# A change to a kernel

A Trainium2 kernel in raw Bass. Each change is traced through the code before it is run; then its result is given, and at the end why.

## The inputs

From the reference program:

~~~python
D_MODEL = 1024
BATCH = 1
SEQ = 512
DEPTH = 1
HEAD_DIM = 64
DSA_HEADS = 8
DSA_LATENT = 128
IDX_HEADS = 8
IDX_DIM = 32
DSA_TOPK_MAX = 256
NSA_HEADS = 8
NSA_KV_HEADS = 2
NSA_GROUP = NSA_HEADS // NSA_KV_HEADS
CMP_LEN = 32
CMP_STRIDE = 16
CMP_HIDDEN = 128
SLC_LEN = 64
SLC_TOPN = 16
WINDOW = 512
FORCE_BONUS = 1e6
Q_BLOCK = 128
D_FF = 4 * D_MODEL
RMS_EPS = 1e-6
NEG_INF = -1e30
WIDTH_A = DSA_HEADS * HEAD_DIM
WIDTH_B = NSA_HEADS * HEAD_DIM
NSA_KV_W = NSA_KV_HEADS * HEAD_DIM
COL_SIZES = (WIDTH_A, DSA_LATENT, IDX_HEADS * IDX_DIM, IDX_DIM, IDX_HEADS,
             WIDTH_B, 6 * NSA_KV_W, 3 * NSA_HEADS, 2 * D_MODEL)
D_IN = WIDTH_A + DSA_LATENT + IDX_HEADS * IDX_DIM + IDX_DIM + IDX_HEADS + WIDTH_B + 6 * NSA_KV_W + 3 * NSA_HEADS + 2 * D_MODEL
kernel_name = "hybrid_dsa_nsa_gated_block"
_drawn_inputs = setup_inputs
def setup_inputs(seed: int = 0) -> dict:
    key = jax.random.key(seed)
    ks = jax.random.split(key, 24)
    f32 = jnp.float32
    L, dh = DEPTH, HEAD_DIM
    def nrm(k, shape, scale):
        return jax.random.normal(k, shape, f32) * scale
    def gain(k, n):
        return 1.0 + 0.05 * jax.random.normal(k, (DEPTH, n), f32)
    return {
        "x": nrm(ks[0], (BATCH, SEQ, D_MODEL), 1.0),
        "g_mix": gain(ks[1], D_MODEL),
        "w_in": nrm(ks[2], (L, D_MODEL, D_IN), D_MODEL ** -0.5),
        "g_q_a": gain(ks[3], dh),
        "g_k_a": gain(ks[4], dh),
        "g_lat_a": gain(ks[5], DSA_LATENT),
        "w_uk_a": nrm(ks[6], (L, DSA_LATENT, dh), DSA_LATENT ** -0.5),
        "w_uv_a": nrm(ks[7], (L, DSA_LATENT, dh), DSA_LATENT ** -0.5),
        "g_q_b": gain(ks[8], dh),
        "g_kc_b": gain(ks[9], dh),
        "g_ks_b": gain(ks[10], dh),
        "g_kw_b": gain(ks[11], dh),
        "pe_cmp_b": nrm(ks[12], (L, CMP_LEN, dh), 0.1),
        "phi_k1_b": nrm(ks[13], (L, CMP_LEN * dh, CMP_HIDDEN), (CMP_LEN * dh) ** -0.5),
        "phi_k2_b": nrm(ks[14], (L, CMP_HIDDEN, dh), CMP_HIDDEN ** -0.5),
        "phi_v1_b": nrm(ks[15], (L, CMP_LEN * dh, CMP_HIDDEN), (CMP_LEN * dh) ** -0.5),
        "phi_v2_b": nrm(ks[16], (L, CMP_HIDDEN, dh), CMP_HIDDEN ** -0.5),
        "w_up_a": nrm(ks[17], (L, WIDTH_A, D_MODEL), WIDTH_A ** -0.5),
        "w_up_b": nrm(ks[18], (L, WIDTH_B, D_MODEL), WIDTH_B ** -0.5),
        "w_out": nrm(ks[19], (L, D_MODEL, D_MODEL), D_MODEL ** -0.5),
        "g_mlp": gain(ks[20], D_MODEL),
        "w_ff1": nrm(ks[21], (L, D_MODEL, D_FF), D_MODEL ** -0.5),
        "w_ff2": nrm(ks[22], (L, D_FF, D_MODEL), D_FF ** -0.5),
    }
def setup_inputs(seed=0):
    import zlib
    import numpy as np
    out = dict(_drawn_inputs(seed))
    spreads = {}
    factors = {'g_q_a': 5.941,
     'g_k_a': 7.701,
     'g_lat_a': 3.301,
     'g_q_b': 8.0,
     'g_kc_b': 23.464,
     'g_ks_b': 8.0,
     'g_kw_b': 8.0,
     'pe_cmp_b': 3.113}
    for name, (base, spread) in spreads.items():
        noise = np.random.default_rng([zlib.crc32(name.encode()), seed]).standard_normal(out[name].shape)
        drawn = base * np.exp(spread * noise) if base else spread * noise
        out[name] = __import__('jax').numpy.asarray(drawn.astype(out[name].dtype))
    for name, factor in factors.items():
        out[name] = (out[name] * factor).astype(out[name].dtype)
    return out
~~~

## The kernel

This version passes the check below. Parts that the changes do not touch are left out, as marked.

~~~python
from contextlib import ExitStack
import concourse.bass as bass
from concourse import mybir
F32 = mybir.dt.float32
F32R = mybir.dt.float32r
ALU = mybir.AluOpType
ACT = mybir.ActivationFunctionType
AX = mybir.AxisListType
P = 128
BANK = 512
SLC_LEN, SLC_TOPN, WINDOW, TOPK_MAX = 64, 16, 512, 256
CMP_LEN, CMP_STRIDE = 32, 16
EPS = 1e-6
# ... lines 14 to 16 left out
S, D, DH, LAT = 512, 1024, 64, 128
H, KH, IH, ID = 8, 2, 8, 32
G = H // KH
WA = WB = H * DH
KVW = KH * DH
FF, HID = 4 * D, 128
TT, KT = S // P, D // P
# ... lines 24 to 30 left out
SLOT = 1024
SLOTS = 4
AHEAD = SLOTS - 1
PARTS = 2
# ... lines 35 to 63 left out
               [0, 1, 1, 0, 0, 0, 0, 0], [1, 1, 0, 0, 0, 1, 0, 0], [0, 0, 0, 0, 0, 0, 0, 0])
TAIL = 1
CMP_AT = 20
# ... lines 67 to 73 stand in the diff
        self.uses = [0] * 8
        self.at = {}
    def use(self, key, bank):
        self.uses[bank] += 1
        self.at[key] = (bank, self.uses[bank])
    def __getitem__(self, key):
        return self.at[key]
def hybrid_layer(nc, xT, x, panels_w, gains_w, small_w, phi1_w, out):
    NCMP = (S - CMP_LEN) // CMP_STRIDE + 1
    CP = NCMP + 1
# ... lines 84 to 90 left out
    first = {}
    for p, panel in enumerate(panels):
        first.setdefault(panel[0], p)
    OUT0, FF1, FF2 = first["w_out"], first["w_ff1"], first["w_ff2"]
    NFF = FF // P
# ... lines 96 to 111 left out
    SLC, WIN, DSA = range(3)
# ... lines 113 to 115 left out
    PROBS = T_LAG + 1
    TAKEN_AT = H + PV_LAG
    RELUS = 4
# ... lines 119 to 166 left out
        for _ in range(min(n, until - next_atom)):
# ... lines 168 to 207 left out
        for _ in range(ready):
# ... lines 209 to 211 left out
        for _ in range(TOPK_ROUNDS[u // H][u % H] if u < NU else 0):
# ... lines 213 to 242 left out
            step("split", *half_split.pop(0))
        if parts:
            round_next()
# ... lines 246 to 256 stand in the diff
            bank.use((*prefix, i), 4 * s + i % 4)
    use_set(("proj", C_IDX), 0)
    use_set(("proj", C_KV1), 1)
    INDEX_HALVES = [(tt, half) for tt in range(1, TT) for half in range(2)]
    for i, what in enumerate(["c", "ki"] + INDEX_HALVES):
        bank.use(("T_idx", what), i % 4)
# ... lines 263 to 272 left out
    rings = {"S": (0, 1), "O": (2, 3), "PT": (4, 5), "tile": (6, 7)}
# ... lines 274 to 277 left out
    for kind, *a in script:
        if kind == "qk":
            use_ring("S", ("S", a[0]))
        elif kind in ("cmpS", "cmpPT", "cmpO", "kc", "kcT", "kwT", "qaT", "fac"):
            ti = max((unit_of_step[(kind, *a)] - TAKEN_AT - 1) // H, -1)
            bank.use((kind, *a), rings["O"][ti % 2])
# ... lines 284 to 286 left out
            use_ring("O", ("O", a[0] // 2))
        elif kind == "tile" and a[1] == 0:
# ... lines 289 to 302 stand in the diff
    rounded += [("qbT", tt, half) for tt in range(TT) for half in range(2) for _ in range(2)]
    rounded += [(kind, *a) for kind, *a in script if kind in ("kcT", "kwT", "qaT")
                for _ in range(1 if kind == "kcT" else 2)]
    QA_TURN = {(half, tt): n for n, (tt, half) in enumerate(QA_ORDER)}
    ROUNDED = {key: i + 1 for i, key in enumerate(rounded)}
    QUERIES = {key: n for n, key in enumerate(key for key in dict.fromkeys(rounded) if key[0] in ("qbT", "qaT"))}
    released = {}
    n_used = 0
    for c in range(len(PROJ)):
        for i in range(3):
            n_used += 1
            released[4 * c + i] = ("used", n_used)
        released[4 * c + 3] = ("full", ("proj", c, TT - 1))
    for t, tile in enumerate(tiles):
        for p in range(tile[3], last_panel[t] + 1):
            released[p] = ("full", ("tile", t))
# ... lines 319 to 328 stand in the diff
        def sem(name):
            return ctx.enter_context(nc.semaphore(name))
# ... lines 331 to 333 left out
        def place(name, shape, at, dt=F32):
            assert name not in names
            names.add(name)
            return nc.alloc_sbuf_tensor_at(name, shape, dt, offset=base + at)
        K = 1024
        stage = place("stage", [P, SLOTS, SLOT], 0)
        w_lo = place("w_lo", [P, SLOTS, SLOT], 0, F32R)
        w_hi = place("w_hi", [P, SLOTS, SLOT], 16 * K, F32R)
        hT_hi = place("hT_hi", [P, KT, S], 32 * K, F32R)
        hT_lo = place("hT_lo", [P, KT, S], 48 * K, F32R)
# ... lines 344 to 357 left out
        rstd_bc = place_small("rstd_bc", [P, S])
# ... lines 359 to 366 left out
        NORMS = {}
        at = 0
# ... lines 369 to 391 left out
        Z = small + 4 * K
# ... lines 393 to 439 left out
        merge = [[place(f"g{m}_{i}", [P, S], at) for i, at in enumerate(ats)] for m, ats in enumerate((
            [Z + k * K for k in (0, 2, 4, 6, 8, 10, 16, 18)],
            [Z + k * K for k in (20, 22, 57, 59, 61, 63)] + [small, small + 2 * K]))]
        oT_hi = [place(f"oT_hi{m}", [P, 4, S], Z + k * K, F32R) for m, k in enumerate((87, 32))]
        oT_lo = [place(f"oT_lo{m}", [P, 4, S], Z + k * K, F32R) for m, k in enumerate((47, 77))]
        mT_hi = place("mT_hi", [P, KT, S], Z + 32 * K, F32R)
# ... lines 446 to 459 stand in the diff
        ss_st = place("ss_st", [P, 2, S], Z + 118 * K, F32R)
        assert base + Z + 126 * K <= nc.sbuf_usable_end
        bank_full = [sem(f"bank_full{b}") for b in range(8)]
        bank_drained = [sem(f"bank_drained{b}") for b in range(8)]
        stage_loaded = [sem(f"stage_loaded{i}") for i in range(SLOTS)]
# ... lines 465 to 511 left out
        m_lo_done = sem("m_lo_done")
        x2_squared = sem("x2_squared")
# ... lines 514 to 519 stand in the diff
        s12_done = sem("s12_done")
        s34_done = sem("s34_done")
        form_hi = sem("form_hi")
        form_lo = sem("form_lo")
# ... lines 524 to 535 left out
        def chained(eng, semaphore):
            count = [0]
            def link(ins):
                count[0] += 1
                ins.then_inc(semaphore, 1)
                eng.wait_ge(semaphore, count[0])
            return link
        def wait_full(eng, key):
            b, n = bank[key]
            eng.wait_ge(bank_full[b], n)
            return psum[:, b, :]
        def wait_drained(eng, key):
            b, n = bank[key]
            eng.wait_ge(bank_drained[b], n)
        def drained(ins, key):
            ins.then_inc(bank_drained[bank[key][0]], 1)
# ... lines 552 to 562 left out
        def probT_of(u):
            _, tt, h = units[u]
# ... lines 565 to 574 left out
        def panel_part(p, part):
            n = size[p]
            if part is None:
                return slice(0, n), PARTS
            return slice(part * n // PARTS, (part + 1) * n // PARTS), 1
# ... lines 580 to 586 stand in the diff
            else:
# ... lines 588 to 603 stand in the diff
        def out_tile(m, tt):
            return (o_b[:, tt, :, :], tt) if m else (o_a[:, tt % 2, :, :], TT + tt)
        def gate_order(t):
            _, m, i = tiles[t][:3]
            return i if m else KT + i
        gates = gate_b[:, :, :].rearrange("p t (h b) -> p t h b", b=3)
        block = ctx.enter_context(nc.Block())
        @block.sync
        def _(sp):
            def load_panel(p):
                if p >= SLOTS:
                    wait_released(sp, p - SLOTS)
                src = panels_w[start_of[p]:start_of[p] + P * size[p]].rearrange("(q n) -> q n", q=P)
                sp.dma_start(stage[:, p % SLOTS, 0:size[p]], src).then_inc(stage_loaded[p % SLOTS], 16)
# ... lines 618 to 620 left out
            for k in range(KT):
                load_xT(k)
                p, part = divmod(k, 2)
                src = panels_w[start_of[p]:start_of[p] + P * size[p]].rearrange("(q n) -> q n", q=P)
                cols = slice(part * half, (part + 1) * half)
                sp.dma_start(stage[:, p, cols], src[:, cols]).then_inc(first_loaded[k], 16)
# ... lines 627 to 646 left out
        def _(pool):
            link = chained(pool, pool_chain)
# ... lines 649 to 700 left out
            for tt in range(TT):
# ... lines 702 to 704 left out
                nc.gpsimd.tensor_tensor(nrstd[:, cols], nrstd[:, cols], q_scale[:, :], ALU.mult).then_inc(qb_scaled, 1)
            wait_drained(pool, "rbc")
            for kind, *a in script:
# ... lines 708 to 722 left out
                elif kind == "inv":
                    ti, = a
                    br, tt, _ = units[ti * H]
# ... lines 726 to 732 left out
                    else:
                        nc.gpsimd.tensor_tensor(dst, inv, gates[:, tt, :, 1 + br, None].to_broadcast([P, H, DH]),
                                                ALU.mult).then_inc(fac_spread, 1)
                elif kind == "split" and a[0] in pool_panels:
                    p, part = a
                    cols, _ = panel_part(p, part)
                    pool.wait_ge(hi_done, PARTS * p + part + 1)
# ... lines 740 to 742 left out
                elif kind == "tile" and tiles[a[0]][0] == "gate" and a[1] == KT - 1:
                    _, m, i = tiles[a[0]][:3]
                    wait_drained(pool, ("tile", a[0]))
                    gi = merge[m][i][:, :]
                    nc.gpsimd.tensor_tensor(gi, gi, rstd_bc[:, :], ALU.mult).then_inc(gate_scaled, 1)
            for i in range(KT):
                pool.wait_ge(x2_squared, i + 1)
                if i:
                    pool.wait_ge(x2_added, i)
                    nc.gpsimd.tensor_tensor(sq2_sum[:, :], sq2_sum[:, :], sq2[:, i % 2, :], ALU.add)\
                        .then_inc(x2_added, 1)
                else:
# ... lines 755 to 761 stand in the diff
                    wait_full(pool, ("pair", n - 2, 3))
                if n == 1:
                    wait_full(pool, "ss")
                nc.gpsimd.tensor_tensor(s_sum[n % 2][:, 2, :], a11, a21, ALU.subtract).then_inc(s34_done, 1)
                pool.wait_ge(s12_done, 2 * n + 2)
                nc.gpsimd.tensor_tensor(s_sum[n % 2][:, 3, :], a12, s_sum[n % 2][:, 1, :], ALU.subtract)\
                    .then_inc(s34_done, 1)
        @block.scalar
        def _(se):
            link = chained(se, act_chain)
            def copy(dst, src, scale=1.0):
                return nc.scalar.activation(dst, src, ACT.Copy, scale=scale)
            def round_panel(p, part=None):
                if p < SLOTS:
                    se.wait_ge(first_loaded[PARTS * p + part], 16)
                else:
                    se.wait_ge(stage_loaded[p % SLOTS], 16 * (p // SLOTS))
                cols, count = panel_part(p, part)
                copy(hi_place(p)[:, cols], stage[:, p % SLOTS, cols]).then_inc(hi_done, count)
            def squares(name, src, dst):
                i, _ = NORMS[name]
# ... lines 783 to 785 left out
            def drain_rows(key, dst, n, tt):
                ps = wait_full(se, key)
                drained(copy(dst, ps[:, 0:n], xrstd[:, tt:tt + 1]), key)
# ... lines 789 to 791 left out
            def drain_T(key, dst, gain=None):
                ps = wait_full(se, key)
                scale = 1.0 if gain is None else gains[:, gain:gain + 1]
                drained(copy(dst, ps[:, 0:dst.shape[1]], scale), key)
            se.wait_ge(consts, 3)
            copy(spare[:, :], ones[:, :].bitcast(F32))
            def round_x(k):
                se.wait_ge(xT_loaded[k], 16)
                copy(hT_hi[:, k, :], xT_in[:, k, 0:S], xT_in[:, k, S:S + 1]).then_inc(h_hi_done, 1)
# ... lines 801 to 929 left out
            for kind, *a in script:
# ... lines 931 to 944 left out
                elif kind == "fac":
                    ti, = a
                    ps = wait_full(se, ("fac", ti))
                    drained(copy(fac[:, :, :], ps.rearrange("p (k t) -> p k t", k=4)), ("fac", ti))
# ... lines 949 to 958 left out
                elif kind == "oT_hi":
# ... lines 960 to 967 left out
                    copy(oT_hi[m][:, :, tt * P:(tt + 1) * P], src).then_inc(oT_hi_done, 1)
# ... lines 969 to 977 left out
                elif kind == "kcT":
                    ps = wait_full(se, ("kcT",))[:, 0:KH * CP].rearrange("p (g c) -> p g c", g=KH)
                    copy(kc_st[:, :, 0, :], ps, gains[:, R_KC:R_KC + 1]).then_inc(high_done, 1)
# ... lines 981 to 992 left out
                elif kind == "tile":
                    t, k = a
                    what, m, i, _, nk, _ = tiles[t]
                    if k == nk - 1 and what == "gate":
                        ps = wait_full(se, ("tile", t))
                        drained(copy(merge[m][i][:, :], ps), ("tile", t))
# ... lines 999 to 1001 left out
                        wait_drained(se, ("tile", t))
                        squares(f"qa{m}{i}", q, square_late[:, 0:2 * P])
# ... lines 1004 to 1017 stand in the diff
                wait_drained(se, ("ff1", f))
                nc.scalar.activation(act[:, f, :], act[:, f, :], ACT.Square).then_inc(squared, 1)
            def round_act(q):
                se.wait_ge(act_done, q + 1)
# ... lines 1022 to 1051 stand in the diff
                ps = wait_full(se, ("pair", n, 0))
                copy(prod1[:, :], ps[:, 0:S // 2]).then_inc(prod1_done, 1)
            def relu_pair(n):
                wait_drained(se, ("pair", n, 3))
                u = pair_out(n, slice(0, 4))
                nc.scalar.activation(u, u, ACT.Relu).then_inc(pair_relu, 1)
            def square_pair(n):
# ... lines 1059 to 1107 stand in the diff
                round_act(q)
        @block.vector
        def _(ve):
            link = chained(ve, dve_chain)
            tt_op = nc.vector.tensor_tensor
            def split_panel(p, part=None):
                cols, count = panel_part(p, part)
                first = PARTS * (p - paired_before(p))
                ve.wait_ge(hi_done, first + (PARTS if part is None else part + 1))
                tt_op(w_lo[:, p % SLOTS, cols], stage[:, p % SLOTS, cols], hi_place(p)[:, cols].bitcast(F32),
                      ALU.subtract)\
                    .then_inc(split_done, count)
# ... lines 1120 to 1138 left out
            first_part, _ = panel_part(0, 0)
            nc.vector.tensor_copy(w_hi[:, 0, first_part], stage[:, 0, first_part]).then_inc(hi_done, 1)
# ... lines 1141 to 1148 left out
            tt_op(c, c, r[:, :, None].to_broadcast([P, TT, LAT]), ALU.mult).then_inc(ev["cn"], 1)
# ... lines 1150 to 1289 left out
            for kind, *a in script:
# ... lines 1291 to 1362 left out
                elif kind == "cmp_soft":
# ... lines 1364 to 1373 left out
                    tt_op(e, e, m[:, :, None].to_broadcast([P, H, CP]), ALU.subtract).then_inc(cmp_soft_in, 1)
                elif kind == "cmp_norm":
# ... lines 1376 to 1383 left out
                    tt_op(e, e, cs[:, :, None].to_broadcast([P, H, CP]), ALU.mult).then_inc(cmp_p, 1)
                elif kind == "cmp_add":
                    tt, = a
                    ps = wait_full(ve, ("cmpO", tt)).rearrange("p (k t) -> p k t", k=4)
                    ins = tt_op(o_b[:, tt, :, :], o_b[:, tt, :, :], ps, ALU.add)
                    drained(ins, ("cmpO", tt))
                    wait_drained(ve, ("cmpO", tt))
                elif kind == "inv":
# ... lines 1392 to 1394 left out
                    nc.vector.reciprocal(row_inv[:, heads], row_sum[:, heads]).then_inc(inv_done, 1)
                elif kind == "close":
                    ti, = a
                    br, tt, _ = units[ti * H]
                    wait_drained(ve, ("fac", ti))
                    ps = wait_full(ve, ("O", ti)).rearrange("p (k t) -> p k t", k=4)
                    if br == WIN:
                        link(tt_op(ps, ps, fac[:, :, :], ALU.mult))
                        o = o_b[:, tt, :, :]
                        ins = tt_op(o, o, ps, ALU.add)
                    else:
# ... lines 1406 to 1408 left out
                        ins = tt_op(o, ps, fac[:, :, :], ALU.mult)
                    drained(ins, ("O", ti))
                    wait_drained(ve, ("O", ti))
                elif kind == "oT_low":
# ... lines 1413 to 1415 left out
                    tok = slice(tt * P, (tt + 1) * P)
# ... lines 1417 to 1420 left out
                elif kind == "mix":
                    t, = a
                    _, m, i = tiles[t][:3]
# ... lines 1424 to 1426 left out
                    drained(tt_op(gi, gi, ps, ALU.mult), ("tile", t))
                    wait_drained(ve, ("tile", t))
                    if m == 0:
                        tt_op(gi, gi, merge[1][i][:, :], ALU.add).then_inc(mixed, 1)
# ... lines 1431 to 1436 stand in the diff
                drained(tt_op(x2T[:, i, :], x2T[:, i, :], ps, ALU.add), ("out", i))
                if i < KT - 1:
                    split_panel(OUT0 + AHEAD + i)
                wait_drained(ve, ("out", i))
                ve.wait_ge(h_hi_done, KT + i + 1)
                nc.vector.scalar_tensor_tensor(out=hT_lo[:, i, :], in0=x2T[:, i, :],
# ... lines 1443 to 1449 stand in the diff
            def split_act(q):
# ... lines 1451 to 1469 stand in the diff
                tt_op(s[:, 0, :], a21, a22, ALU.add).then_inc(s12_done, 1)
                ve.wait_ge(s12_done, 2 * n + 1)
# ... lines 1472 to 1491 stand in the diff
                drained(tt_op(pair_out(n, slice(0, 1)), prod1[:, :], ps[:, second], ALU.add), ("pair", n, 0))
            def sum_67(n):
                ps = wait_full(ve, ("pair", n, 1))
                link(tt_op(pair_out(n, slice(1, 2)), prod1[:, :], ps[:, first], ALU.add))
                drained(tt_op(pair_out(n, slice(2, 3)), pair_out(n, slice(1, 2)), ps[:, second], ALU.add),
                        ("pair", n, 1))
# ... lines 1498 to 1504 stand in the diff
            def sum_34(n):
                ps = wait_full(ve, ("pair", n, 3))
# ... lines 1507 to 1531 stand in the diff
                    sum_34(n - 1)
                low_last(n)
                sum_12(n)
                if n + 1 < PAIRS:
                    sum_s12(n + 1)
                sum_67(n)
# ... lines 1538 to 1562 stand in the diff
            for b in Y_ORDER:
                ps = wait_full(ve, ("y", b))
                tt_op(x2T[:, b, :], x2T[:, b, :], ps, ALU.add).then_inc(y_done, 1)
        @block.tensor
        def _(te):
# ... lines 1568 to 1573 left out
            def full(ins, key):
                ins.then_inc(bank_full[bank[key][0]], 1)
            def product(dst, a_h, a_l, b_h, b_l, start, stop):
                mm(dst, a_h, b_h, start=start, stop=False)
                mm(dst, a_h, b_l, start=False, stop=False)
                return mm(dst, a_l, b_h, start=False, stop=stop)
            def transposes(key, blocks):
                dst = open_bank(key)
                for i, src in enumerate(blocks):
                    rows, cols = src.shape
                    last = nc.tensor.transpose(dst[0:cols, i * rows:(i + 1) * rows], src, ident[0:rows, 0:rows])
# ... lines 1585 to 1591 left out
            def first_k_tiles(n):
                dst = [open_bank(("proj", 0, tt))[:, 0:n] for tt in range(TT)]
                toks = [slice(tt * P, (tt + 1) * P) for tt in range(TT)]
                for k in range(2):
# ... lines 1596 to 1604 left out
                    for tt in range(TT):
                        last = mm(dst[tt], hT_hi[:, k, toks[tt]], w_lo[:, 0, cols], start=False, stop=False)
# ... lines 1607 to 1715 left out
            for kind, *a in script:
# ... lines 1717 to 1814 left out
                elif kind == "tile":
# ... lines 1816 to 1820 left out
                    if what == "qa":
                        n = 2 * P
                        tok = slice(i * P, (i + 1) * P)
                        for kk in (2 * k, 2 * k + 1):
# ... lines 1825 to 1827 left out
                            last = product(dst[:, 0:n], hT_hi[:, kk, tok], hT_lo[:, kk, tok],
                                           w_hi[:, q % SLOTS, cols], w_lo[:, q % SLOTS, cols],
                                           start=kk == 0, stop=kk == KT - 1)
                    else:
# ... lines 1832 to 1835 left out
                        last = product(dst, w_hi[:, p % SLOTS, cols], w_lo[:, p % SLOTS, cols], b_hi[:, k, :],
# ... lines 1837 to 1839 left out
            def in_turns(n):
                half = KT // 2
                return [(0, 0), (1, 0), (0, half), (1, half)] + [(i, k) for i in range(2, n) for k in (0, half)]
            for i, k0 in in_turns(KT):
                slot = (OUT0 + i) % SLOTS
                if k0 == 0:
                    wait_split(te, OUT0 + i)
                dst = open_bank(("out", i)) if k0 == 0 else psum[:, bank[("out", i)][0], :]
                for k in range(k0, k0 + KT // 2):
# ... lines 1849 to 1851 left out
                    last = product(dst, w_hi[:, slot, cols], w_lo[:, slot, cols], mT_hi[:, k, :], mT_lo[k][:, :],
# ... lines 1853 to 1855 left out
            def plain_part(f, k0):
                p = FF1 + f
                if k0 == 0:
                    wait_split(te, p)
                dst = open_bank(("ff1", f)) if k0 == 0 else psum[:, bank[("ff1", f)][0], :]
                for k in range(k0, k0 + KT // 2):
                    cols = k_place(k)
                    if f == 0:
                        te.wait_ge(h_lo_done, KT + k + 1)
                    last = product(dst, hi_place(p)[:, cols], w_lo[:, p % SLOTS, cols], hT_hi[:, k, :], hT_lo[:, k, :],
# ... lines 1866 to 1872 stand in the diff
                    dst = open_bank("ss")
                    for i in range(2):
                        last = mm(dst, ones[:, 0:1].to_broadcast([P, P]), ss_st[:, i, :], start=i == 0, stop=i == 1)
                    full(last, "ss")
            first, second = slice(0, S // 2), slice(S // 2, S)
# ... lines 1878 to 1913 stand in the diff
                te.wait_ge(a_lo_done, q + 1)
                for b in Y_ORDER:
                    dst = open_bank(("y", b)) if q == 0 else psum[:, b, :]
                    cols = slice(b * P, (b + 1) * P)
                    last = product(dst, hi_place(FF2 + q)[:, cols], w_lo[:, slot, cols], a_hi[:, q % SLOTS, :],
# ... lines 1919 to 1921 left out
                if q < NFF - 1:
                    last.then_inc(panel_used, 1)
# ... lines 1924 to 1930 left out
    for name, k0, k, c0, n in panel_list():
        cols = np.arange(c0, c0 + n)
# ... lines 1933 to 1957 left out
~~~

## The check

Each version is built for the chip and then run in the instruction-level simulator with its race detector on. The run must end, and the outputs must be finite and agree with the reference within bounds. A version can fail by a data race, a semaphore race, a deadlock, NaN or inf, wrong values, a read of memory that it has not written, or a refusal by the build. The simulator fills memory that was never written with NaN and refuses most reads of bytes that still belong to an earlier tile.

## Change 1, to the kernel above

~~~diff
--- before.py
+++ after.py
@@ -67,7 +67,7 @@
 QA_PLACES = 52, 53, 55, 56, 60, 62, 64, 68
 OB_PLACES, OA_PLACES = (70, 80, 81, 82), (85, 95, 96)
 WARM = 8
-PLAIN_FIRST, PLAIN_LAST = 4, 2
+PLAIN = 2
 GELU_IN, GELU_CUBE = 0.7978845608028654, 0.044715
 class Banks:
     def __init__(self):
@@ -246,11 +246,9 @@
     assert next_split == OUT0 + AHEAD
     FF1_BANKS = 7
     B_SS = 7
-    PAIRS = (NFF - PLAIN_FIRST - PLAIN_LAST) // 2
-    LAST = NFF - PLAIN_LAST
-    PLAIN = [*range(PLAIN_FIRST), *range(LAST, NFF)]
-    assert FF1 % SLOTS == 0 and PLAIN_FIRST == SLOTS and PLAIN_LAST == 2
-    Y_ORDER = [6, 7, 0, 1, 2, 3, 4, 5]
+    PAIRS = (NFF - PLAIN) // 2
+    assert FF1 % SLOTS == 0 and FF2 % SLOTS == 0 and PLAIN == 2 and PAIRS % 2
+    Y_ORDER = [4, 5, 6, 7, 0, 1, 2, 3]
     bank = Banks()
     def use_set(prefix, s, count=4):
         for i in range(count):
@@ -289,14 +287,12 @@
             use_ring("tile", ("tile", a[0]))
     for i in range(KT):
         bank.use(("out", i), i % FF1_BANKS)
-    for f in range(PLAIN_FIRST):
+    for f in range(PLAIN):
         bank.use(("ff1", f), (f + KT) % FF1_BANKS)
     bank.use("ss", B_SS)
     for n in range(PAIRS):
         for i in range(4):
             bank.use(("pair", n, i), n % 2 * 4 + i)
-    for f in range(LAST, NFF):
-        bank.use(("ff1", f), PAIRS % 2 * 4 + f - LAST)
     for b in range(8):
         bank.use(("y", b), b)
     rounded = ["ki"] + INDEX_HALVES + ["ksT", "ksT", "kaT"]
@@ -319,10 +315,10 @@
     for i in range(KT):
         released[OUT0 + i] = ("full", ("out", i))
     for f in range(NFF):
-        if f in PLAIN:
+        if f < PLAIN:
             released[FF1 + f] = ("full", ("ff1", f))
         else:
-            released[FF1 + f] = ("full", ("pair", (f - PLAIN_FIRST) // 2, 3 * (f % 2)))
+            released[FF1 + f] = ("full", ("pair", (f - PLAIN) // 2, 3 * (f % 2)))
         released[FF2 + f] = ("used", n_used + f + 1)
     USED_FF2 = n_used
     with ExitStack() as ctx:
@@ -446,14 +442,14 @@
         mT_lo = [place(f"mT_lo{i}", [P, S], Z + k * K, F32R) for i, k in enumerate((0, 2, 4, 6, 8, 10, 16, 18))]
         act = place("act", [P, NFF, S], Z)
         a_lo = place("a_lo", [P, NFF, S], Z, F32R)
-        a_hi = place("a_hi", [P, SLOTS, S], Z + 64 * K, F32R)
+        a_hi = place("a_hi", [P, SLOTS, S], Z + 112 * K, F32R)
         sq2 = place("sq2", [P, 2, S], Z + 112 * K)
         sq2_sum = place("sq2_sum", [P, S], Z + 116 * K)
         h2 = place("h2", [P, KT, S], Z + 48 * K)
         t_at = [(Z + 72 * K, Z + 84 * K), (Z + 76 * K, Z + 88 * K), (Z + 80 * K, Z + 92 * K), (Z - 4 * K, Z + 122 * K)]
-        t_hi = [place(f"t_hi{i}", [P, KT // 2, S // 2], at, F32R) for i, (at, _) in enumerate(t_at)]
-        t_sum = [place(f"t_sum{i}", [P, KT // 2, S // 2], at) for i, (_, at) in enumerate(t_at)]
-        t_lo = [place(f"t_lo{i}", [P, KT // 2, S // 2], at, F32R) for i, (_, at) in enumerate(t_at)]
+        t_hi = [place(f"t_hi{i}", [P, 4, S // 2], at, F32R) for i, (at, _) in enumerate(t_at)]
+        t_sum = [place(f"t_sum{i}", [P, 4, S // 2], at) for i, (_, at) in enumerate(t_at)]
+        t_lo = [place(f"t_lo{i}", [P, 4, S // 2], at, F32R) for i, (_, at) in enumerate(t_at)]
         s_sum = [place(f"s_sum{i}", [P, 4, SLOT // 2], Z + k * K) for i, k in enumerate((64, 112))]
         s_lo = [place(f"s_lo{i}", [P, 4, SLOT // 2], Z + k * K, F32R) for i, k in enumerate((64, 112))]
         prod1 = place("prod1", [P, S // 2], Z + 120 * K)
@@ -514,6 +510,7 @@
         x2_added = sem("x2_added")
         squared = sem("squared")
         h2_done = sem("h2_done")
+        t_chain = sem("t_chain")
         t_summed = sem("t_summed")
         t_hi_done = sem("t_hi_done")
         t_lo_done = sem("t_lo_done")
@@ -580,7 +577,7 @@
         def drains_probT(u):
             return "vector" if units[u][0] == DSA and u % 2 else "scalar"
         def paired_before(p):
-            return 2 * PAIRS if p >= FF1 + LAST else 0
+            return 2 * PAIRS if p >= FF2 else 0
         def wait_split(eng, p):
             if p in pool_panels:
                 eng.wait_ge(pool_split_done, PARTS * (p - pool_panels[0] + 1))
@@ -588,16 +585,16 @@
                 others = (len(pool_panels) if p > pool_panels[-1] else 0) + paired_before(p)
                 eng.wait_ge(split_done, PARTS * (p + 1 - others))
         def hi_place(p):
-            return w_hi[:, (p + (2 if p >= FF1 + LAST else 0)) % SLOTS, :]
+            return w_hi[:, HI_ORDER[p % SLOTS] if p >= FF2 else p % SLOTS, :]
         def wait_loaded(eng, p):
             eng.wait_ge(stage_loaded[p % SLOTS], 16 * (p // SLOTS))
         def pair_panels(n):
-            p = FF1 + PLAIN_FIRST + 2 * n
+            p = FF1 + PLAIN + 2 * n
             return [[t[:, (p + i) % SLOTS, j * SLOT // 2:(j + 1) * SLOT // 2] for j in range(2)]
                     for t in (stage, w_lo) for i in range(2)]
-        T_ORDER = [0, 2, 1, 3]
+        HI_ORDER = [0, 2, 3, 1]
         def pair_out(n, quarters):
-            f = PLAIN_FIRST + 2 * n
+            f = PLAIN + 2 * n
             return act[:, f:f + 2, :].rearrange("p f t -> p (f t)")[:, quarters.start * S // 2:quarters.stop * S // 2]
         def k_place(k):
             return slice((k // 2 + k % 2 * KT // 2) * P, (k // 2 + k % 2 * KT // 2 + 1) * P)
@@ -755,7 +752,7 @@
                     nc.gpsimd.tensor_copy(sq2_sum[:, :], sq2[:, 0, :]).then_inc(x2_added, 1)
             for n in range(PAIRS):
                 (a11, a12), (a21, _), _, _ = pair_panels(n)
-                p = FF1 + PLAIN_FIRST + 2 * n
+                p = FF1 + PLAIN + 2 * n
                 wait_loaded(pool, p)
                 wait_loaded(pool, p + 1)
                 if n >= 2:
@@ -1004,14 +1001,20 @@
                     elif k == nk - 1 and m == 0:
                         se.wait_ge(mixed, i + 1)
                         copy(mT_hi[:, i, :], merge[0][i][:, :]).then_inc(m_hi_done, 1)
+            def round_t(i):
+                se.wait_ge(t_summed, i + 1)
+                copy(t_hi[i][:, :, :], t_sum[i][:, :, :]).then_inc(t_hi_done, 1)
             for i in range(KT):
                 wait_drained(se, ("out", i))
                 copy(hT_hi[:, i, :], x2T[:, i, :], gains[:, R_GMLP + i:R_GMLP + i + 1]).then_inc(h_hi_done, 1)
                 if i >= 2:
                     se.wait_ge(x2_added, i - 1)
                 nc.scalar.activation(sq2[:, i % 2, :], x2T[:, i, :], ACT.Square).then_inc(x2_squared, 1)
-                round_panel(OUT0 + AHEAD + i)
+                if i < KT - 1:
+                    round_panel(OUT0 + AHEAD + i)
                 copy(h2[:, i, :], x2T[:, i, :], gains[:, R_GMLP + i:R_GMLP + i + 1]).then_inc(h2_done, 1)
+                if i and i % 2 == 0:
+                    round_t(i // 2 - 1)
             def square_u(f):
                 ps = wait_full(se, ("ff1", f))
                 drained(nc.scalar.activation(act[:, f, :], ps, ACT.Relu), ("ff1", f))
@@ -1022,30 +1025,27 @@
                 if q >= SLOTS:
                     wait_released(se, FF2 + q - SLOTS)
                 copy(a_hi[:, q % SLOTS, :], act[:, q, :]).then_inc(a_hi_done, 1)
-            def round_t(i):
-                se.wait_ge(t_summed, i + 1)
-                copy(t_hi[T_ORDER[i]][:, :, :], t_sum[T_ORDER[i]][:, :, :]).then_inc(t_hi_done, 1)
             def round_first(n):
-                p = FF1 + PLAIN_FIRST + 2 * n
+                p = FF1 + PLAIN + 2 * n
                 wait_loaded(se, p)
                 wait_full(se, ("pair", n - 1, 0) if n else ("ff1", 0))
                 copy(w_hi[:, 0, :], stage[:, p % SLOTS, :]).then_inc(form_hi, 1)
             def round_s12(n):
-                wait_full(se, ("pair", n - 1, 2) if n else ("ff1", 1))
+                wait_full(se, ("pair", n - 1, 2) if n else ("out", KT - 2))
                 se.wait_ge(s12_done, 2 * n + 2)
-                copy(w_hi[:, 1, :], s_sum[n % 2][:, 0:2, :].rearrange("p a n -> p (a n)")).then_inc(form_hi, 1)
+                copy(w_hi[:, 2, :], s_sum[n % 2][:, 0:2, :].rearrange("p a n -> p (a n)")).then_inc(form_hi, 1)
             def round_s34(n):
                 if n:
                     se.wait_ge(s4_used, n)
                 else:
-                    wait_full(se, ("ff1", 2))
+                    wait_full(se, ("out", KT - 1))
                 se.wait_ge(s34_done, 2 * n + 2)
-                copy(w_hi[:, 2, :], s_sum[n % 2][:, 2:4, :].rearrange("p a n -> p (a n)")).then_inc(form_hi, 1)
+                copy(w_hi[:, 3, :], s_sum[n % 2][:, 2:4, :].rearrange("p a n -> p (a n)")).then_inc(form_hi, 1)
             def round_last(n):
-                p = FF1 + PLAIN_FIRST + 2 * n + 1
+                p = FF1 + PLAIN + 2 * n + 1
                 wait_loaded(se, p)
-                wait_full(se, ("pair", n - 1, 3) if n else ("ff1", 3))
-                copy(w_hi[:, 3, 0:SLOT // 2], stage[:, p % SLOTS, SLOT // 2:]).then_inc(form_hi, 1)
+                wait_full(se, ("pair", n - 1, 3) if n else ("ff1", 1))
+                copy(w_hi[:, 1, 0:SLOT // 2], stage[:, p % SLOTS, SLOT // 2:]).then_inc(form_hi, 1)
             def take_prod1(n):
                 if n:
                     wait_drained(se, ("pair", n - 1, 1))
@@ -1059,49 +1059,39 @@
                 se.wait_ge(pair_relu, n + 1)
                 u = pair_out(n, slice(0, 4))
                 nc.scalar.activation(u, u, ACT.Square).then_inc(squared, 2)
-            round_panel(FF1 + 3)
             se.wait_ge(x2_added, KT)
             copy(ss_st[:, 0, :], sq2_sum[:, :]).then_inc(ss_hi_done, 1)
-            round_t(0)
-            round_t(1)
+            round_t(3)
+            round_s12(0)
             square_u(0)
             round_first(0)
-            round_t(2)
-            round_t(3)
-            square_u(1)
-            square_u(2)
-            round_s12(0)
             round_s34(0)
             for n in range(PAIRS):
                 round_last(n)
                 if n:
                     relu_pair(n - 1)
                 else:
-                    square_u(3)
+                    square_u(1)
                 take_prod1(n)
                 if n + 1 < PAIRS:
                     round_first(n + 1)
                 else:
-                    round_panel(FF1 + LAST)
+                    round_panel(FF2)
                 if n:
                     square_pair(n - 1)
                 if n + 1 < PAIRS:
                     round_s12(n + 1)
                     round_s34(n + 1)
                 else:
+                    round_act(0)
                     wait_full(se, ("pair", n, 2))
-                    round_panel(FF1 + LAST + 1)
+                    round_panel(FF2 + 1)
+                    round_act(1)
                     se.wait_ge(s4_used, n + 1)
-                    round_panel(FF2)
+                    round_panel(FF2 + 2)
+                    round_act(2)
             relu_pair(PAIRS - 1)
             square_pair(PAIRS - 1)
-            round_panel(FF2 + 1)
-            round_act(0)
-            square_u(LAST)
-            round_panel(FF2 + 2)
-            round_act(1)
-            square_u(LAST + 1)
-            round_act(2)
             for q in range(AHEAD, NFF):
                 if FF2 + q < len(panels):
                     round_panel(FF2 + q)
@@ -1431,6 +1421,19 @@
                         if i:
                             split_merged(i - 1)
             split_merged(KT - 1)
+            def sum_t(i):
+                ve.wait_ge(h2_done, 2 * i + 2)
+                t, flat = t_sum[i], h2[:, 2 * i:2 * i + 2, :]
+                tt_op(t[:, 0::2, :], flat[:, :, S // 2:], flat[:, 0, :].rearrange("p (a t) -> p a t", a=2), ALU.subtract)\
+                    .then_inc(t_chain, 1)
+                ve.wait_ge(t_chain, 2 * i + 1)
+                tt_op(t[:, 1, :], flat[:, 1, S // 2:], t[:, 0, :], ALU.subtract).then_inc(t_chain, 1)
+                ve.wait_ge(t_chain, 2 * i + 2)
+                tt_op(t[:, 3, :], flat[:, 1, 0:S // 2], t[:, 1, :], ALU.subtract).then_inc(t_summed, 1)
+            def low_t(i):
+                ve.wait_ge(t_hi_done, i + 1)
+                tt_op(t_lo[i][:, :, :], t_sum[i][:, :, :], t_hi[i][:, :, :].bitcast(F32), ALU.subtract)\
+                    .then_inc(t_lo_done, 1)
             ve.wait_ge(x_reloaded, 16)
             for i in range(KT):
                 ps = wait_full(ve, ("out", i))
@@ -1443,7 +1446,10 @@
                                                scalar=gains[:, R_GMLP + i:R_GMLP + i + 1],
                                                in1=hT_hi[:, i, :].bitcast(F32), op0=ALU.mult, op1=ALU.subtract)\
                     .then_inc(h_lo_done, 1)
-            split_panel(OUT0 + AHEAD + KT - 1)
+                if i and i % 2 == 0:
+                    sum_t(i // 2 - 1)
+                elif i >= 3:
+                    low_t((i - 3) // 2)
             def scale_act(q):
                 ve.wait_ge(squared, q + 1)
                 tt_op(act[:, q, :], act[:, q, :], rstd_bc[:, :], ALU.mult).then_inc(act_done, 1)
@@ -1451,19 +1457,10 @@
                 ve.wait_ge(a_hi_done, q + 1)
                 tt_op(a_lo[:, q, :], act[:, q, :], a_hi[:, q % SLOTS, :].bitcast(F32), ALU.subtract)\
                     .then_inc(a_lo_done, 1)
-            even, odd = [h2[:, i::2, :] for i in range(2)]
             first, second = slice(0, S // 2), slice(S // 2, S)
-            def sum_t(i, a, b):
-                ins = tt_op(t_sum[i][:, :, :], a, b, ALU.subtract)
-                ins.then_inc(t_summed, 1)
-            def low_t(i):
-                ve.wait_ge(t_hi_done, i + 1)
-                t = T_ORDER[i]
-                tt_op(t_lo[t][:, :, :], t_sum[t][:, :, :], t_hi[t][:, :, :].bitcast(F32), ALU.subtract)\
-                    .then_inc(t_lo_done, 1)
             def sum_s12(n):
                 (a11, _), (a21, a22), _, _ = pair_panels(n)
-                p = FF1 + PLAIN_FIRST + 2 * n
+                p = FF1 + PLAIN + 2 * n
                 wait_loaded(ve, p)
                 wait_loaded(ve, p + 1)
                 s = s_sum[n % 2]
@@ -1472,20 +1469,20 @@
                 tt_op(s[:, 1, :], s[:, 0, :], a11, ALU.subtract).then_inc(s12_done, 1)
             def low_first(n):
                 ve.wait_ge(s34_done, 2 * n + 2)
-                ve.wait_ge(form_hi, 4 * n + 1)
-                p = FF1 + PLAIN_FIRST + 2 * n
+                ve.wait_ge(form_hi, 4 * n + (1 if n else 2))
+                p = FF1 + PLAIN + 2 * n
                 tt_op(w_lo[:, p % SLOTS, :], stage[:, p % SLOTS, :], w_hi[:, 0, :].bitcast(F32), ALU.subtract)\
                     .then_inc(form_lo, 1)
             def low_s(n, i):
-                ve.wait_ge(form_hi, 4 * n + 2 + i)
+                ve.wait_ge(form_hi, 4 * n + (2 + i if n or i else 1))
                 two = slice(2 * i, 2 * i + 2)
                 tt_op(s_lo[n % 2][:, two, :].rearrange("p a n -> p (a n)"),
-                      s_sum[n % 2][:, two, :].rearrange("p a n -> p (a n)"), w_hi[:, 1 + i, :].bitcast(F32),
+                      s_sum[n % 2][:, two, :].rearrange("p a n -> p (a n)"), w_hi[:, 2 + i, :].bitcast(F32),
                       ALU.subtract).then_inc(form_lo, 1)
             def low_last(n):
                 ve.wait_ge(form_hi, 4 * n + 4)
                 _, (_, a22), _, (_, a22_lo) = pair_panels(n)
-                tt_op(a22_lo, a22, w_hi[:, 3, 0:SLOT // 2].bitcast(F32), ALU.subtract).then_inc(form_lo, 1)
+                tt_op(a22_lo, a22, w_hi[:, 1, 0:SLOT // 2].bitcast(F32), ALU.subtract).then_inc(form_lo, 1)
             def sum_12(n):
                 ps = wait_full(ve, ("pair", n, 0))
                 ve.wait_ge(prod1_done, n + 1)
@@ -1498,7 +1495,7 @@
             def sum_5(n):
                 ps = wait_full(ve, ("pair", n, 2))
                 wait_drained(ve, ("pair", n, 1))
-                f = PLAIN_FIRST + 2 * n
+                f = PLAIN + 2 * n
                 src = pair_out(n, slice(1, 3)).rearrange("p (a t) -> p a t", a=2)
                 drained(tt_op(act[:, f:f + 2, second], src, ps[:, None, first].to_broadcast([P, 2, S // 2]), ALU.add),
                         ("pair", n, 2))
@@ -1507,25 +1504,13 @@
                 wait_drained(ve, ("pair", n, 2))
                 u = pair_out(n, slice(1, 3))
                 drained(tt_op(u, u, ps, ALU.add), ("pair", n, 3))
-            split_panel(FF1 + 3)
-            ve.wait_ge(h2_done, KT)
-            sum_t(0, even[:, :, second], even[:, :, first])
-            sum_t(2, odd[:, :, second], even[:, :, second])
-            ve.wait_ge(t_summed, 1)
-            sum_t(1, odd[:, :, second], t_sum[0][:, :, :])
-            ve.wait_ge(t_summed, 3)
-            sum_t(3, odd[:, :, first], t_sum[1][:, :, :])
             ve.wait_ge(ss_hi_done, 1)
             tt_op(ss_st[:, 1, :], sq2_sum[:, :], ss_st[:, 0, :].bitcast(F32), ALU.subtract).then_inc(ss_lo_done, 1)
-            for i in range(4):
-                low_t(i)
-            ps = wait_full(ve, "ss")
-            drained(nc.vector.tensor_scalar(rstd_bc[:, :], ps, 1.0 / D, EPS, ALU.mult, ALU.add), "ss")
-            wait_drained(ve, "ss")
-            link(nc.vector.reciprocal(rstd_bc[:, :], rstd_bc[:, :]))
+            sum_t(3)
             sum_s12(0)
+            low_t(3)
+            low_s(0, 0)
             low_first(0)
-            low_s(0, 0)
             low_s(0, 1)
             for n in range(PAIRS):
                 if n:
@@ -1538,25 +1523,32 @@
                 if n + 1 < PAIRS:
                     low_first(n + 1)
                 else:
-                    split_panel(FF1 + LAST)
+                    split_panel(FF2)
+                    scale_act(0)
                 sum_5(n)
+                if n == 0:
+                    ps = wait_full(ve, "ss")
+                    drained(nc.vector.tensor_scalar(rstd_bc[:, :], ps, 1.0 / D, EPS, ALU.mult, ALU.add), "ss")
+                    wait_drained(ve, "ss")
+                elif n <= TT:
+                    r = rstd_bc[:, (n - 1) * P:n * P]
+                    link(nc.vector.reciprocal(r, r))
                 if n + 1 < PAIRS:
                     low_s(n + 1, 0)
                     low_s(n + 1, 1)
                 else:
-                    split_panel(FF1 + LAST + 1)
-                    split_panel(FF2)
-            scale_act(0)
+                    scale_act(1)
+                    split_act(0)
+                    split_panel(FF2 + 1)
+                    scale_act(2)
+                    split_act(1)
+                    split_panel(FF2 + 2)
+                    split_act(2)
             sum_34(PAIRS - 1)
-            split_panel(FF2 + 1)
-            scale_act(1)
-            split_act(0)
-            scale_act(2)
-            split_panel(FF2 + 2)
-            split_act(1)
             for q in range(AHEAD, NFF):
                 scale_act(q)
-                split_act(q - 1)
+                if q > AHEAD:
+                    split_act(q - 1)
                 if FF2 + q < len(panels):
                     split_panel(FF2 + q)
             split_act(NFF - 1)
@@ -1866,7 +1858,7 @@
                                    start=k == 0, stop=k == KT - 1)
                 if k0:
                     full(last, ("ff1", f))
-            for f, k0 in in_turns(PLAIN_FIRST):
+            for f, k0 in in_turns(PLAIN):
                 plain_part(f, k0)
                 if f == 1 and k0:
                     te.wait_ge(ss_lo_done, 1)
@@ -1878,36 +1870,34 @@
             def block_product(dst, a_h, a_l, b_h, b_l):
                 for k in range(KT // 2):
                     cols = slice(k * P, (k + 1) * P)
-                    last = product(dst, a_h[:, cols], a_l[:, cols], b_h[:, k, :], b_l[:, k, :], start=k == 0,
+                    last = product(dst, a_h[:, cols], a_l[:, cols], b_h[k], b_l[k], start=k == 0,
                                    stop=k == KT // 2 - 1)
                 return last
-            even, odd = [(hT_hi[:, i::2, :], hT_lo[:, i::2, :]) for i in range(2)]
-            t = [(t_hi[i], t_lo[i]) for i in range(4)]
+            def tokens(odd, tok):
+                return [[h[:, 2 * k + odd, tok] for k in range(KT // 2)] for h in (hT_hi, hT_lo)]
+            t = [[[part[k][:, i, :] for k in range(KT // 2)] for part in (t_hi, t_lo)] for i in range(4)]
             for n in range(PAIRS):
                 _, _, (a11_lo, a12_lo), (_, a22_lo) = pair_panels(n)
-                block = [w_hi[:, i // 2, i % 2 * SLOT // 2:(i % 2 + 1) * SLOT // 2] for i in range(7)]
+                block = [w_hi[:, i // 2, i % 2 * SLOT // 2:(i % 2 + 1) * SLOT // 2] for i in (0, 1, 4, 5, 6, 7, 2)]
                 s = s_lo[n % 2]
-                te.wait_ge(form_lo, 4 * n + 1)
+                te.wait_ge(form_lo, 4 * n + (1 if n else 2))
                 dst = open_bank(("pair", n, 0))
-                block_product(dst[:, first], block[0], a11_lo, even[0][:, :, first], even[1][:, :, first])
-                full(block_product(dst[:, second], block[1], a12_lo, odd[0][:, :, first], odd[1][:, :, first]),
+                block_product(dst[:, first], block[0], a11_lo, *tokens(0, first))
+                full(block_product(dst[:, second], block[1], a12_lo, *tokens(1, first)),
                      ("pair", n, 0))
                 te.wait_ge(t_lo_done, 4)
                 te.wait_ge(form_lo, 4 * n + 2)
                 dst = open_bank(("pair", n, 1))
-                block_product(dst[:, first], block[3], s[:, 1, :], t[1][0], t[1][1])
+                block_product(dst[:, first], block[3], s[:, 1, :], *t[1])
                 te.wait_ge(form_lo, 4 * n + 3)
-                full(block_product(dst[:, second], block[4], s[:, 2, :], t[2][0], t[2][1]), ("pair", n, 1))
+                full(block_product(dst[:, second], block[4], s[:, 2, :], *t[2]), ("pair", n, 1))
                 dst = open_bank(("pair", n, 2))
-                full(block_product(dst[:, first], block[2], s[:, 0, :], t[0][0], t[0][1]), ("pair", n, 2))
+                full(block_product(dst[:, first], block[2], s[:, 0, :], *t[0]), ("pair", n, 2))
                 dst = open_bank(("pair", n, 3))
-                block_product(dst[:, first], block[5], s[:, 3, :], odd[0][:, :, second], odd[1][:, :, second])\
+                block_product(dst[:, first], block[5], s[:, 3, :], *tokens(1, second))\
                     .then_inc(s4_used, 1)
                 te.wait_ge(form_lo, 4 * n + 4)
-                full(block_product(dst[:, second], block[6], a22_lo, t[3][0], t[3][1]), ("pair", n, 3))
-            for f in range(LAST, NFF):
-                for k0 in (0, KT // 2):
-                    plain_part(f, k0)
+                full(block_product(dst[:, second], block[6], a22_lo, *t[3]), ("pair", n, 3))
             for q in range(NFF):
                 slot = (FF2 + q) % SLOTS
                 wait_split(te, FF2 + q)
~~~

### Trace

1. The diff, in order.
- Constants: `PLAIN = 2`, so `PAIRS = (32-2)//2 = 15`. `Y_ORDER` becomes 4..7, 0..3.
- Banks: plain ff1 uses only f = 0, 1, and the trailing plain tiles go.
- `released`: pair indices are based on 2.
- Buffers: `a_hi` moves from Z+64K to Z+112K. The `t_*` shapes stay `[P, 4, 256]`.
- Semaphore `t_chain` is new.
- `paired_before`, `hi_place` and `HI_ORDER = [0, 2, 3, 1]` change.
- Pool: panel base only.
- ACT: `round_t` moves into the out loop. `round_s12` writes w_hi 2, `round_s34` w_hi 3, `round_last` w_hi 1. `round_s12(0)` comes first. The tail gains `round_act`.
- DVE: `sum_t` and `low_t` work per k pair. `low_s(0, 0)` now precedes `low_first(0)`, with new `form_hi` thresholds. The reciprocal is spread over n = 1..4.
- PE: `block`, `tokens`, `t` and the `form_lo` threshold for n = 0 change.

2. Banks. `("out", i)` takes 0..6, then 0 again. ff1 0 and 1 take (0+8)%7 = 1 and 2, and ss takes 7. Pair 0 takes 0..3, pair 1 takes 4..7, and pair 14 takes 0..3. Y starts on 4..7, which pair 13 used. Y on bank 3 needs `sum_34(14)`. DVE reaches it after `split_act(2)`, whose inputs need only pair 14's products and `s4_used` 15, not Y. No cycle.

3. w_hi slots. `round_panel(OUT0 + AHEAD + i)` for i < 7 ends at OUT0+9 = FF1+1. Slot 2 last held OUT0+6, and `round_s12(0)` waits for `("out", KT - 2)`, which is out 6. Slot 3 held OUT0+7, and `round_s34(0)` waits for out 7. Slots 0 and 1 held ff1 0 and 1, and `round_first(0)` and `round_last(0)` wait for those. The block list (0,1,4,5,6,7,2) reads slots 0, 2, 3 and the first half of 1, as written. For pair 14, FF2 goes to slot 0 after pair (14,0) is full (`take_prod1`), FF2+1 to slot 2 after (14,2), and FF2+2 to slot 3 after `s4_used` 15. FF2+3 goes to slot 1 after its stage load, which needs (14,3). All closed.

4. Counts. At FF2, `paired_before` is 30. Rounded whole panels before it number FF1+2 = FF2-30, so `hi_done` and `split_done` thresholds agree. `squared` rises 1, 2, then by 2 per pair in act order, so `scale_act(2)` waiting for 3 gets pair 0.

5. The t sums. `t[:, 0::2, :]` gives T0 = even second - even first and T2 = odd second - even second. T1 = odd second - T0, and T3 = odd first - T1. `t_chain` gets two increments per call, with waits 2i+1 and 2i+2. At i = 2, ACT's `round_t(0)` waits for `t_summed` 1. DVE reaches `sum_t(0)` after `split_panel(OUT0+5)`, whose rounding ACT issued just before. At i = 3 `low_t(0)` waits for `t_hi_done` 1. i = 6 and 7 do the same for index 2, and index 3 follows the loop. No cycle.

6. Is writing t_sum 0 (Z+84K..88K) during the out loop too early for `oT_hi[0]` (Z+87K..95K) or `oT_lo[1]` (Z+77K..85K)? DVE has by then seen out 2 full. The Trainium skill's TensorE page states that matmuls complete in program order, so the earlier up projections have read them. Buffers among the left-out lines cannot be judged here.

7. `a_hi` at Z+112K..120K overlaps `s_sum[1]`, last used by pair 13. `round_act(0)` waits for `scale_act(0)`, which follows `sum_67(14)` and so pair (14,1) full. Closed. prod1 at Z+120K is outside it.

8. `form_lo` for n = 0: `low_s(0, 0)` gives 1, `low_first(0)` 2, `low_s(0, 1)` 3 and `low_last(0)` 4. PE waits 2, 2, 3, 4. The a11/a12 lows and the S1/S2 lows are both present at 2. `form_hi` for n = 0: s12 gives 1, first 2, s34 3, last 4. DVE waits 1, 2, 3, 4. The counts are right.

9. What did the old order carry besides the counts? `low_first` holds `ve.wait_ge(s34_done, 2 * n + 2)`. It touches only w_lo and stage, yet the calls after it inherit that wait. `s_sum[0]` and `s_lo[0]` both lie at Z+64K..72K. `low_s(0, 0)` writes `s_lo[0][:, 0:2, :]`, Z+64K..68K. The pool reads `s_sum[n % 2][:, 1, :]` (Z+66K..68K) in `tensor_tensor(s_sum[n % 2][:, 3, :], a12, s_sum[n % 2][:, 1, :], ALU.subtract)`, whose completion brings `s34_done` to 2.

10. Does anything else order that pool read before the DVE write at n = 0? The DVE sequence is `sum_t(3)`, `sum_s12(0)`, `low_t(3)`, `low_s(0, 0)`. `low_t(3)` waits for `t_hi_done` 4, from ACT's `round_t(3)`. `low_s(0, 0)` waits for `form_hi` 1, from ACT's `round_s12(0)`, which waits only for out 6 full and `s12_done` 2. ACT's first `s34_done` wait is in `round_s34(0)`, later. The pool read also starts on `s12_done` 2. The read and the write are therefore two branches from one event, with no edge between them.

11. In time: the pool must also finish S3 (a11 - a21) before its S4 operation. ACT rounds 1024 columns after the same event, then DVE overwrites. Nothing holds DVE back if the pool is late. S4 could then use the low residue in place of S2.

12. Other pairs: for n ≥ 1 `low_first(n)` still precedes `low_s(n, 0)`, so `s34_done` 2n+2 covers the read. `sum_s12(n + 1)` follows pair (n,0) full, so PE has finished with s_lo of pair n-1. For `s_sum[1]`, the pool's `wait_full(pool, "ss")` covers sq2_sum and ss_st. The new order exposes only pair 0.

13. Weighing: banks, slots, counts and tail order close, and no cycle appears. The open place is pair 0, where DVE writes Z+66K..68K while the pool's read of the same bytes is unordered. The missing edge is there on every schedule, while wrong values would depend on timing. The race detector should report it first.

Verdict before the run: it fails with a data race (chance of passing: 4 in 100).

### Result

The version failed with a data race.

~~~text
RaceCondition: Single-core race (core 0)
WRITE(s_lo0_178) without proper synchronization with prior op READ(s_sum0_176) which is Pool instruction #165, but this WRITE is only synchronized with Pool instructions through #163.
Prior Instruction I-789 :  PL TensorTensor wait:S[s12_done]>=2 out=[dt.float32@s_sum0_176_set+1536:[[2048, 128], [1, 512]]] in=[dt.float32@stage_49_set+2560:[[4096, 128], [1, 512]], dt.float32@s_sum0_176_set+512:[[2048, 128], [1, 512]]] op=AluOpType.subtract  update:S[s34_done]++1
Current Instruction I-3779 : DVE TensorTensor wait:S[form_hi]>=1 out=[dt.float32r@s_lo0_178_set:[[2048, 128], [1, 1024]]] in=[dt.float32@s_sum0_176_set:[[2048, 128], [1, 1024]], dt.float32@w_hi_51_set+2048:[[4096, 128], [1, 1024]]] op=AluOpType.subtract  update:S[form_lo]++1
~~~

## Trying a fix

Steps 9 and 10 already name this fault. I-789 is the pool's S4 subtract reading `s_sum[0][:, 1, :]`; I-3779 is `low_s(0, 0)` overwriting those bytes after only `form_hi` 1. DVE needs `s34_done` 2 before that call, which keeps the new order.

~~~diff
--- before.py
+++ after.py
@@ -1510,4 +1510,5 @@
             sum_s12(0)
             low_t(3)
+            ve.wait_ge(s34_done, 2)
             low_s(0, 0)
             low_first(0)
~~~

The count of 2 arrives when the pool's S4 operation of pair 0 completes, so its read precedes the DVE write. That operation needs loaded panels, the finished squares and `s12_done` 2, all signalled without `low_s(0, 0)`, so no cycle appears. Counts and space are unchanged. Later pairs still wait in `low_first(n)`. The remaining risk is a second fault hidden behind the first, mainly in left-out buffers under the earlier `t_sum` writes or in the new tail. Chance of passing: 87 in 100.

The patched version passed the check.

The run bears out the cause and that the added wait closes no cycle; nothing was run on a chip. The patch cures the fault: `s34_done` 2 marks the end of Pool's read, and the new call order and `form_lo` counts stay. It gives up only the overlap of `low_s(0, 0)` with Pool's two subtractions for pair 0. At n = 0 the same wait inside `low_first` is now redundant; the run reported no other fault.

## Why change 1 failed

The deciding rule comes from the Trainium skill's architecture page: engines run in parallel and are ordered only through semaphores. It calls unsynchronised access to the same memory a real hazard, so a chip could form S4 from the residue. How often it would is not run.

Before the change, `low_first(0)` stood ahead of `low_s(0, 0)`, and in-order issue on DVE passed its completion wait on to the later write.

The trace in hindsight. The forecast before the first run was right. Steps 9 and 10 decided it: the wait inside `low_first` also guarded the next call, and the read and the write both branch from `s12_done` 2.

Step 9 has one false phrase: "It touches only w_lo and stage". `low_first` also reads `w_hi[:, 0, :]`; the finding does not depend on it.

The patched version keeps the change's call order and thresholds, so its pass settles for the simulator that the banks, `w_hi` slots, counts, t sums and tail order of steps 2 to 8 hold, PE's first `form_lo` wait of 2 at n = 0 included. It also shows no fault in the left-out buffers that step 6 left open. Step 11's late Pool is not run.

To carry over. When a change reorders two calls on one engine, list the semaphore waits inside the call that moves later. Check whether the call now ahead overwrites bytes whose earlier readers or writers only those waits covered, or reads bytes whose writers only those waits covered, perhaps under an aliased name.
